# A change to a kernel

A Trainium2 kernel in raw Bass. Each change is traced through the code before it is run; then its result is given, and at the end why.

## The inputs

From the reference program:

~~~python
D_MODEL = 1024
BATCH = 1
SEQ = 512
DEPTH = 1
DEC_BATCH = 8
DEC_SEQ = 1
PAST_LEN = 4096
PAGE_SIZE = 128
CHUNK = 128
A_HEADS = 8
A_HEAD_DIM = D_MODEL // A_HEADS
A_WIDTH = A_HEADS * A_HEAD_DIM
B_HEAD_DIM = 64
B_HEADS = D_MODEL // B_HEAD_DIM
B_WIDTH = B_HEADS * B_HEAD_DIM
W_LORA = 64
A_LORA = 64
G_LORA = 128
SHIFT_WIDTH = 3 * B_WIDTH + W_LORA + A_LORA + G_LORA
OFF_U = 0
OFF_V = A_WIDTH
OFF_SHIFT = 2 * A_WIDTH
OFF_GATE_A = OFF_SHIFT + SHIFT_WIDTH
OFF_GATE_B = OFF_GATE_A + D_MODEL
IN_COLS = OFF_GATE_B + D_MODEL
N_GROUPS = 4
EXPERTS_PER_GROUP = 8
N_EXPERTS = N_GROUPS * EXPERTS_PER_GROUP
TOP_K = 2
D_EXPERT = 256
RMS_EPS = 1e-6
LN_EPS = 1e-5
GN_EPS = 64e-5
kernel_name = 'hybrid_sgu_rwkv7_hmoe_step'
~~~

The reference program's inputs, by name, type and shape:

~~~text
x_prompt: float32 [1, 512, 1024]
x_sample: float32 [8, 1, 1024]
state_wkv: float32 [1, 8, 16, 64, 64]
state_shift: float32 [1, 8, 3328]
norm_mix_w: float32 [1, 1024]
w_in: float32 [1, 1024, 7424]
sgu_ln_w: float32 [1, 8, 128]
sgu_ln_b: float32 [1, 8, 128]
sgu_w_s: float32 [1, 8, 128, 128]
sgu_b: float32 [1, 8, 128]
rwkv_mu: float32 [1, 3328]
w_lora_up: float32 [1, 64, 1024]
w_bias: float32 [1, 1024]
a_lora_up: float32 [1, 64, 1024]
a_bias: float32 [1, 1024]
g_lora_up: float32 [1, 128, 1024]
k_k: float32 [1, 1024]
k_a: float32 [1, 1024]
r_k: float32 [1, 16, 64]
lnx_w: float32 [1, 16, 64]
lnx_b: float32 [1, 16, 64]
proj_a: float32 [1, 1024, 1024]
proj_b: float32 [1, 1024, 1024]
w_out: float32 [1, 1024, 1024]
norm_ffn_w: float32 [1, 1024]
router_group: float32 [1, 1024, 4]
router_group_bias: float32 [1, 4]
router_expert: float32 [1, 1024, 32]
router_expert_bias: float32 [1, 32]
moe_w_gate: float32 [1, 32, 1024, 256]
moe_w_up: float32 [1, 32, 1024, 256]
moe_w_down: float32 [1, 32, 256, 1024]
norm_final_w: float32 [1024]
~~~

## The kernel

This version passes the check below. Parts that the changes do not touch are left out, as marked.

~~~python
import math
from contextlib import ExitStack
import concourse.bass as bass
from concourse import mybir
F32 = mybir.dt.float32
I32 = mybir.dt.int32
ALU = mybir.AluOpType
ACT = mybir.ActivationFunctionType
AX = mybir.AxisListType
P = 128
D = 1024
NK = D // P
TP = 512
TS = 8
T = TP + TS
TH = T // 2
NT = TP // P
HD = 64
NP = D // P
# ... lines 20 to 23 left out
LEVELS = (2, 4, 8, 16, 32)
OFF_V = D
OFF_SHIFT = 2 * D
SHIFT = 3 * D + 256
NSH = SHIFT // P
OFF_GA = OFF_SHIFT + SHIFT
# ... lines 30 to 34 left out
CAP = P // 2
SLOTS = 7
SPARE = 26 % SLOTS
EXTRA = 2 * T // CAP
DECAY = -math.exp(-0.5)
RMS_EPS, LN_EPS, GN_EPS = 1e-6, 1e-5, 64e-5
# ... lines 41 to 46 stand in the diff
    def did(self, ins):
        ins.then_inc(self.sem, 1)
        self.n += 1
# ... lines 50 to 55 stand in the diff
    bits = y.bitcast(I32)
    step.did(eng.tensor_scalar(bits, x.bitcast(I32), -0.5, float(0x5f3759df), ALU.mult, ALU.add))
    step.wait()
    for _ in range(3):
        step.did(eng.tensor_tensor(t, y, y, ALU.mult))
        step.wait()
        step.did(eng.scalar_tensor_tensor(out=t, in0=t, scalar=-0.5, in1=x, op0=ALU.mult, op1=ALU.mult))
        step.wait()
        step.did(eng.scalar_tensor_tensor(out=y, in0=t, scalar=1.5, in1=y, op0=ALU.add, op1=ALU.mult))
        step.wait()
def halves(ap):
    return ap[:, :, 0:TH]
def split(ap):
    return ap.rearrange("p (a t) -> p a t", a=2)
def vec(m, name):
    start, rows = VEC[name]
    return m.vecs[:, start:start + rows]
def open_phase(nc):
    ctx, sems = ExitStack(), []
    def sem(name):
        sems.append(nc.alloc_semaphore(name))
        return sems[-1]
    def close():
        nc.clear_and_free_semaphores(sems)
        nc.all_engine_barrier()
    ctx.callback(close)
    return ctx, (lambda n, s, d=F32: ctx.enter_context(nc.sbuf_tensor(n, s, d))), \
        (lambda n, s, d=F32: ctx.enter_context(nc.psum_tensor(n, s, d))), sem
def constants(eng, m, step, s_ident, wide):
    def select(view, op, base, pattern, cm, fill):
        step.wait()
        step.did(eng.affine_select(out=view, in_=view, compare_op=op, fill=fill, base=base,
                                   pattern=pattern, channel_multiplier=cm))
# ... lines 89 to 95 left out
    step.wait()
    eng.sem_inc(s_ident, 1)
    step.wait()
# ... lines 99 to 101 left out
    for half in range(2):
        rows = m.causal[HD * half:HD * (half + 1), :]
        select(rows[:, 0:CH], ALU.is_gt, 0, [[1, CH]], -1, 0.0)
        select(rows[:, CH:P], ALU.is_ge, 0, [[1, CH]], -1, 0.0)
    for n, b in enumerate((1,) + LEVELS):
        above = n == 0
        part = wide[:, n, :].rearrange("p (a two b) -> p a two b", two=2, b=b)[:, :, 1 if above else 0, :]
        step.wait()
        step.did(eng.memset(part, 1.0))
        select(part, ALU.is_ge, 0 if above else -b, [[-2 * b, P // (2 * b)], [0, b]], 1, 0.0)
        select(part, ALU.is_ge, b - 1 if above else 2 * b - 1, [[2 * b, P // (2 * b)], [0, b]], -1, 0.0)
        select(wide[:, n, :], ALU.not_equal, 0, [[-1, P]], 1, 1.0)
    step.wait()
    for half in range(2):
        own = slice(HD * half, HD * (half + 1))
# ... lines 117 to 205 stand in the diff
    step.wait()
    step.did(eng.scalar_tensor_tensor(out=out, in0=diff[:, :], scalar=mu, in1=cols[:, 1:T + 1],
                                      op0=ALU.mult, op1=ALU.add))
    step.wait()
def project(eng, out, weights, xT):
    for h in range(2):
        for k in range(NK):
            last = eng.matmul(out[:, h, 0:TH], weights[:, k, :], xT[:, k, h * TH:(h + 1) * TH],
                              start=(k == 0), stop=(k == NK - 1))
# ... lines 215 to 289 stand in the diff
        lw = sb("rk_lw", [P, 2, P])
        cols = [sb(f"rk_cols{j}", [P, T + 1]) for j in range(3)]
        diff = sb("rk_diff", [P, T])
        rate = sb("rk_rate", [P, T])
        tw = sb("rk_tw", [P, T])
        ta = sb("rk_ta", [P, T])
        kk2 = sb("rk_kk2", [P, T])
        rkk = sb("rk_rkk", [P, T])
# ... lines 298 to 303 stand in the diff
        s_w = [sem("r_w0"), sem("r_w1")]
        names = ("step", "proj", "cols", "zw", "za", "tw", "ta", "ss", "bo", "ss_read", "bo_read",
                 "kk", "kk2", "rkk", "r_used", "k_used", "v_used", "lw_used", "rate_used", "ln", "rn")
        (s_step, s_proj, s_cols, s_zw, s_za, s_tw, s_ta, s_ss, s_bo, s_ss_read, s_bo_read, s_kk, s_kk2,
# ... lines 308 to 316 stand in the diff
                       .then_inc(s_w[slot], 16)
                eng.dma_start(lw[0:HD, slot, :], a["w_lora_up"][0, :, bass.ds(pair * P, P)]).then_inc(s_w[slot], 16)
                eng.dma_start(lw[HD:P, slot, :], a["a_lora_up"][0, :, bass.ds(pair * P, P)]).then_inc(s_w[slot], 16)
            for slot in range(2):
                load(slot, slot)
            with eng.Fori(1, NP // 2) as i:
                for slot in range(2):
                    eng.wait_ge(s_proj, i * 6 + (3 * slot - 3))
# ... lines 325 to 330 stand in the diff
                        n = 3 * h + j
                        eng.wait_ge(s_cols, i * 6 + (n + 1))
# ... lines 333 to 338 stand in the diff
                        last.then_inc(s_out, 1)
                    eng.wait_ge(s_w[h], i * 80 + 80)
                    proj(0)
                    z(slice(0, HD), s_zw, s_bo_read, h + 1)
                    proj(1)
                    z(slice(HD, P), s_za, s_tw, h + 1)
# ... lines 345 to 347 left out
                    for half in range(2):
                        last = eng.matmul(pss[:, half, 0:TH], m.headones[:, :], kk2[:, half * TH:(half + 1) * TH],
                                          start=True, stop=True)
                    last.then_inc(s_ss, 1)
                    eng.wait_ge(s_rkk, i * 2 + h + 1)
                    eng.wait_ge(s_ta, i * 2 + h + 1)
                    for half in range(2):
                        last = eng.matmul(psz[:, half, 0:TH], m.headones[:, :], rkk[:, half * TH:(half + 1) * TH],
                                          start=True, stop=True)
# ... lines 357 to 362 stand in the diff
                    def copy_cols(j):
                        eng.wait_ge(s_proj, i * 6 + (3 * h + j + 1))
                        eng.wait_ge(used[j], i * 2 + h + 1)
                        eng.activation(split(cols[j][:, 1:T + 1]), halves(psp[(3 * h + j) % 2]), ACT.Copy).then_inc(s_cols, 1)
                    def half_tanh(out, sem_in, free, bias, sem_out):
                        eng.wait_ge(sem_in, i * 2 + h + 1)
                        eng.wait_ge(free, i * 2 + h + 1)
                        eng.activation(split(out[:, :]), halves(psz), ACT.Tanh, scale=0.5,
                                       bias=m.half_bias[:, bias, bass.ds(i * 2 + h, 1)]).then_inc(sem_out, 1)
                    copy_cols(0)
                    half_tanh(tw, s_zw, s_lw_used, 0, s_tw)
                    copy_cols(1)
                    half_tanh(ta, s_za, s_rate_used, 1, s_ta)
                    eng.wait_ge(s_kk, i * 2 + h + 1)
                    eng.activation(kk2[:, :], m.kk[:, bass.ds(i * 2 + h, 1), :].rearrange("p a t -> p (a t)"),
                                   ACT.Square).then_inc(s_kk2, 1)
                    copy_cols(2)
                    eng.wait_ge(s_ss_read, i * 2 + h + 2)
                    eng.activation(norm[:, :], norm[:, :], ACT.Ln).then_inc(s_ln, 1)
                    eng.wait_ge(s_ln, i * 2 + h + 1)
# ... lines 383 to 388 stand in the diff
            step.did(eng.memset(m.cum[:, :, :].rearrange("p n (c t) -> p n c t", t=CH + 1)[:, :, :, 0:1], 0.0))
            step.did(eng.memset(carry[:, :, :], 1.0))
            step.wait()
            step.did(eng.memset(carry[:, :, 0:1], 0.0))
            step.wait()
            first = step.n
            for s in used + [s_lw_used, s_rate_used, s_ss_read, s_bo_read]:
                eng.sem_inc(s, 1)
            with eng.Fori(0, NP // 2) as i:
                body = Steps(eng, s_step, i * RKV_STEPS + first)
                for h in range(2):
# ... lines 400 to 402 left out
                    def col(name, add=0):
                        return m.vecs[:, bass.ds(pair + (VEC[name][0] + add), 1)]
                    def shifted(j, out):
                        eng.wait_ge(s_cols, i * 6 + (3 * h + j + 3))
                        prev = m.shift_prev[:, bass.ds(pair + j * NP, 1), :].rearrange("p a t -> p (a t)")
                        shift_mix(eng, body, m, cols[j], diff, out, col("rwkv_mu", j * NP), prev)
                        last = m.shift_last[:, :, bass.ds(pair + j * NP, 1)].rearrange("p t a -> p (t a)")
                        eng.tensor_copy(last, cols[j][:, TP:T + 1]).then_inc(used[j], 1)
# ... lines 411 to 417 left out
                    body.wait()
# ... lines 419 to 421 left out
                    eng.tensor_scalar(at(m.kk), kx[:, :], col("k_k"), None, ALU.mult).then_inc(s_kk, 1)
# ... lines 423 to 427 left out
                    body.wait()
                    body.did(eng.tensor_scalar(rate[:, :], rate[:, :], -1.0, col("k_a"), ALU.add, ALU.mult))
                    body.wait()
                    body.did(eng.scalar_tensor_tensor(out=at(m.k), in0=rate[:, :], scalar=1.0, in1=kx[:, :],
                                                      op0=ALU.add, op1=ALU.mult))
                    body.wait()
# ... lines 434 to 437 left out
                    eng.tensor_scalar(split(norm[:, :]), halves(pss), 1e-24, None, ALU.max).then_inc(s_ss_read, 1)
                    eng.wait_ge(s_bo, pair + 1)
                    eng.tensor_tensor(split(at(m.bonus)), halves(psz), split(at(m.v)), ALU.mult).then_inc(s_bo_read, 1)
# ... lines 441 to 445 left out
def load_uv(eng, m, a, slot, h):
    for n, off in enumerate((OFF_V, 0)):
        eng.dma_start(m.w_uv[:, slot, n], w_cols(a["w_in"], slice(h * P + off, h * P + off + P))).then_inc(m.s_uv[slot], 16)
def phase_chunks(nc, m, a):
    ctx, sb, ps, sem = open_phase(nc)
    with ctx:
# ... lines 452 to 462 left out
        st = sb("ck_st", [P, NP, HD])
        sh = m.lora_in[0:3 * NSH, 0:3 * P].rearrange("r (n c) -> r n c", n=3)
        sto = m.kk_flat[0:HD, 0:NP * P].rearrange("i (n c) -> i n c", c=P)
        bank = [[m.psv[:, 0], m.psv[:, 1], ps("ck_b02", [P, 512]), ps("ck_b03", [P, 512])],
                [ps(f"ck_b1{n}", [P, 512]) for n in range(4)]]
        s_step, s_zero, s_px, s_pi, s_ar, s_bk, s_fin, s_sto, s_out = \
            (sem("k_" + n) for n in ("step", "zero", "px", "pi", "ar", "bk", "fin", "sto", "out"))
        s_lw, s_sv, s_sh, s_sv_e, s_sh_e = (sem("k_" + n) for n in ("lw", "sv", "sh", "sv_e", "sh_e"))
        def pair_sems(name):
            return [sem(f"k_{name}{g}") for g in range(G)]
        s_eo, s_tb, s_zt, s_w, s_x, s_z, s_rhs, s_u, s_y, s_s = \
            (pair_sems(n) for n in ("eo", "tb", "zt", "w", "x", "z", "rhs", "u", "y", "s"))
        s_mb, s_lk, s_nb, s_bkt, s_v_e, s_x1, s_z1, s_w_e, s_x_e, s_z_e, s_rh_e, s_u_e, s_y_e, s_st, s_s0 = \
# ... lines 476 to 478 left out
        block = ctx.enter_context(nc.Block())
# ... lines 480 to 483 left out
        def b64(ap, at=0):
# ... lines 485 to 500 left out
        def b_k_rows(eng, c, rows):
            at = tokens(c)
            others = hi if rows == lo else lo
            eng.tensor_tensor(bk[rows, :, rows], m.br[rows, :, at], pi[rows, :, :], ALU.mult).then_inc(s_bk, 1)
            eng.tensor_tensor(bk[rows, :, others], m.k[rows, :, at], pi[rows, :, :], ALU.mult).then_inc(s_bk, 1)
        @block.tensor
        def _(eng):
# ... lines 508 to 522 left out
            def turn_x(c, g):
                eng.wait_ge(s_x1[g], c + 1)
                eng.wait_ge(s_mb[g], c + 1)
                for n, p, own, other in heads(g):
                    last = eng.matmul(b64(bank[g][0])[own, n, :], X[own, p, :], m.ident[own, own], start=True, stop=True)
                last.then_inc(s_zt[g], 1)
            def turn_bk_v(c, g):
                b = bank[g]
                if c:
                    eng.wait_ge(s_st[g], c)
# ... lines 533 to 542 left out
            def level(c, lv):
                for g in range(G):
# ... lines 545 to 552 left out
                    last.then_inc(s_w[g], 1)
                for g in range(G):
# ... lines 555 to 567 left out
                    new_x.then_inc(s_x[g], 1)
# ... lines 569 to 632 left out
            project(eng, m.psv, m.w_uv[:, 0, 0], m.xT).then_inc(m.s_v0, 1)
            for g in range(G):
                eng.wait_ge(s_st[g], NC)
# ... lines 636 to 639 left out
        def _(eng):
            def exponentials(c):
                eng.wait_ge(s_bk, c * 4)
                eng.activation(pi[:, :, :], running(c, 1, CH + 1), ACT.Exp, scale=-1.0).then_inc(s_pi, 1)
# ... lines 644 to 648 left out
            for n, t in ((0, m.r), (2, m.k), (3, m.v), (4, m.kk), (5, m.br)):
                eng.activation(V[:, n, :].rearrange("p (b n) -> p b n", b=TS), t[:, :, TP:T].rearrange("p n b -> p b n"),
                               ACT.Copy).then_inc(s_lw, 1)
# ... lines 652 to 657 left out
            for c in range(NC):
                for g in range(G):
                    eng.wait_ge(s_zt[g], c + 1)
                    eng.activation(Z[:, grp(g), :], b64(bank[g][0]), ACT.Copy).then_inc(s_z1[g], 1)
                for g in range(G):
                    if c:
                        eng.wait_ge(s_st[g], c)
                        eng.wait_ge(s_y[g], c)
                        eng.activation(wv[lo, grp(g), 0, :], st[lo, grp(g), :], ACT.Copy).then_inc(s_s0[g], 1)
                for g in range(G):
                    b = bank[g]
                    eng.wait_ge(s_tb[g], c + 1)
                    eng.activation(bkt[:, grp(g), :], b4(b[2]), ACT.Copy).then_inc(s_bkt[g], 1)
                    if g == 1:
                        eng.activation(wv[hi, grp(g), 0, :], b64(b[3])[hi], ACT.Copy).then_inc(s_v_e[g], 1)
                        eng.activation(wv[lo, grp(g), 1, :], b64(b[3])[lo], ACT.Copy).then_inc(s_v_e[g], 1)
                for lv in range(NL):
                    if lv < NL - 1:
                        for g in range(G):
                            eng.wait_ge(s_z[g], c * (NL - 1) + lv + 1)
                            eng.activation(Z[:, grp(g), :], b64(bank[g][2]), ACT.Copy).then_inc(s_z_e[g], 1)
                    for g in range(G):
                        eng.wait_ge(s_x[g], c * NL + lv + 1)
# ... lines 681 to 695 left out
        def _(eng):
# ... lines 697 to 765 left out
        def _(eng):
# ... lines 767 to 803 left out
        def _(eng):
            for h in range(2):
                load_uv(eng, m, a, h, h)
            eng.wait_ge(s_sh_e, 1)
            eng.dma_start(a["new_shift_prompt"][0, 0].rearrange("(c p) -> c p", p=P), sh[0:NSH, 0, :]).then_inc(s_out, 16)
            eng.dma_start(a["new_shift_sample"][0, 0:2].rearrange("t (c p) -> (t c) p", p=P), sh[NSH:3 * NSH, 0, :]).then_inc(s_out, 16)
            for n in range(1, 3):
                eng.dma_start(a["new_shift_sample"][0, 3 * n - 1:3 * n + 2].rearrange("t (c p) -> (t c) p", p=P), sh[:, n, :])\
                   .then_inc(s_out, 16)
            eng.wait_ge(s_sto, G)
            eng.dma_start(a["new_wkv_prompt"][0, 0].rearrange("(n e) i j -> i n e j", e=2),
                          sto[:, :, :].rearrange("i n (e j) -> i n e j", e=2)).then_inc(m.s_wkv, 16)
            eng.wait_ge(s_out, 64)
def phase_gating(nc, m, a):
    ctx, sb, ps, sem = open_phase(nc)
    with ctx:
# ... lines 820 to 827 left out
        st = sb("uv_st", [P, NT + 1, 6])
        mv = sb("uv_mv", [P, NT + 1, 2])
        rstd = sb("uv_rstd", [P, NT + 1])
        var = sb("uv_var", [P, NT + 1])
        half = sb("uv_half", [P, NT + 1])
        pause = sb("uv_pause", [P, 1])
        gate = sb("uv_gate", [P, T])
        psv = m.psv
        psu = ps("uv_psu", [P, 2, 512])
        pst = ps("uv_pst", [P, 512])
        psx = ps("uv_psx", [P, 512])
        psw = ps("uv_psw", [P, 512])
        pss = ps("uv_pss", [P, 512])
        (s_row, s_pv, s_pu, s_gv, s_gu, s_t, s_ve, s_rs, s_vn, s_sp, s_ya, s_step, s_zero, s_vns, s_cv) = \
            (sem("u_" + n) for n in ("row", "pv", "pu", "gv", "gu", "t", "ve", "rs", "vn", "sp", "ya", "step", "zero",
                                     "vns", "cv"))
        block = ctx.enter_context(nc.Block())
        row = lambda ap: ap.rearrange("l h d -> l (h d)").partition_broadcast(P).rearrange("p l d -> p (l d)")
        @block.sync
        def _(eng):
            for t, src in ((lnw, a["sgu_ln_w"]), (lnb, a["sgu_ln_b"]), (sbias, a["sgu_b"])):
                eng.dma_start(t[:, :], row(src)).then_inc(s_row, 16)
            for h in range(2, NP):
                eng.wait_ge(s_pu, h - 1)
                load_uv(eng, m, a, h % 2, h)
            eng.wait_ge(m.s_wkv, 16)
            for e in range(2):
                eng.dma_start(m.S[HD * e:HD * (e + 1)],
                              a["state_wkv"][0].rearrange("b (n e) i j -> e (b n) i j", e=2)[e]).then_inc(m.s_S, 16)
            for n in range(4):
                load_merge(eng, m, a, n)
            eng.wait_ge(s_vns, NP)
            eng.dma_start(a["new_chunk_v_sample"].rearrange("l b t h d -> (l b t) (h d)"), vns[:, :]).then_inc(s_cv, 16)
            eng.wait_ge(s_cv, 16)
        @block.tensor
        def _(eng):
# ... lines 864 to 891 left out
        def _(eng):
            eng.sem_inc(s_gv, 1)
            eng.sem_inc(s_gu, 1)
            def gelu_v(h):
                if h:
                    eng.wait_ge(s_pv, h)
                else:
                    eng.wait_ge(m.s_v0, 1)
                eng.activation(split(gv[:, :]), halves(psv), ACT.Gelu_apprx_tanh).then_inc(s_gv, 1)
            gelu_v(0)
            for h in range(NP):
                eng.wait_ge(s_pu, h + 1)
                eng.wait_ge(s_ya, h + 1)
                eng.activation(split(gu[:, :]), halves(psu), ACT.Gelu_apprx_tanh).then_inc(s_gu, 1)
                if h < NP - 1:
                    gelu_v(h + 1)
        @block.vector
        def _(eng):
# ... lines 910 to 914 left out
            with eng.Fori(0, NP // 2) as i:
                body = Steps(eng, s_step, i * GATING_STEPS)
                for x in range(2):
# ... lines 918 to 920 left out
                    for c in range(NT + 1):
                        n = P if c < NT else TS
                        src = pst[:, c * P:(c + 1) * P] if c < NT else psx[0:TS, 0:P]
# ... lines 924 to 933 left out
                    for c in range(NT + 1):
                        n = P if c < NT else TS
                        src = pst[:, c * P:(c + 1) * P] if c < NT else psx[0:TS, 0:P]
# ... lines 937 to 968 left out
def phase_merge(nc, m, a):
    ctx, sb, ps, sem = open_phase(nc)
    with ctx:
# ... lines 972 to 974 left out
        sq = sb("mg_sq", [P, 2, TP])
# ... lines 976 to 987 left out
        psp = ps("mg_psp", [P, 2, 512])
        psl = ps("mg_psl", [P, 2, 512])
        psn = [ps(f"mg_psn{n}", [P, 512]) for n in range(2)]
        (s_gl, s_pg, s_g, s_pp, s_mg, s_m, s_yc, s_sq, s_v, s_var, s_l, s_og, s_ln, s_rs, s_yb, s_step) = \
            (sem("m_" + n) for n in ("gl", "pg", "g", "pp", "mg", "m", "yc", "sq", "v", "var", "l", "og", "ln", "rs",
                                     "yb", "step"))
        (s_ys, s_yst, s_ysr, s_ms, s_ycs, s_sqs, s_vs, s_vars, s_lns, s_rss, s_ybs, s_pool, s_sdone, s_cv) = \
# ... lines 995 to 1002 left out
        block = ctx.enter_context(nc.Block())
# ... lines 1004 to 1008 left out
        def _(eng):
            eng.dma_start(gl[:, :], a["g_lora_up"][0]).then_inc(s_gl, 16)
            eng.dma_start(m.gf[:, :], a["norm_ffn_w"].partition_broadcast(P).rearrange("p l d -> p (l d)")).then_inc(m.s_rt, 16)
            for name, cols in (("group", slice(0, NG)), ("expert", slice(NG, NG + NE))):
                eng.dma_start(m.rt[:, :, cols], a["router_" + name][0].rearrange("(k p) c -> p k c", p=P)).then_inc(m.s_rt, 16)
                eng.dma_start(m.rb[:, cols], a[f"router_{name}_bias"].partition_broadcast(P).rearrange("p l d -> p (l d)"))\
                   .then_inc(m.s_rt, 16)
            for n in range(4, 2 * NP):
                if n == 15:
                    eng.wait_ge(s_sdone, 1)
                    for e in range(2):
                        eng.dma_start(a["new_wkv_sample"][0].rearrange("b (n e) i j -> e (b n) i j", e=2)[e],
                                      m.S[HD * e:HD * (e + 1)]).then_inc(s_cv, 16)
                    eng.dma_start(m.w_lo[:, :].rearrange("p (k c) -> p k c", c=D),
                                  a["w_out"][0, 0:NK // 2 * P].rearrange("(k p) c -> p k c", p=P)).then_inc(m.s_w_out, 16)
                eng.wait_ge(s_pp, n - 3)
                load_merge(eng, m, a, n)
            eng.wait_ge(s_cv, 32)
        @block.tensor
        def _(eng):
# ... lines 1029 to 1071 left out
        def _(eng):
# ... lines 1073 to 1101 left out
        def _(eng):
# ... lines 1103 to 1179 left out
        def _(eng):
            eng.wait_ge(s_ybs, 1)
            step = Steps(eng, s_pool)
            def do(ins):
                step.did(ins)
                step.wait()
            step.did(eng.tensor_tensor(m.S[:, :, :], m.S[:, :, :], over_i(wd), ALU.mult))
            do(eng.tensor_tensor(T1, over_j(sa[:, :]), over_i(b), ALU.mult))
            do(eng.tensor_tensor(m.S[:, :, :], m.S[:, :, :], T1, ALU.add))
            do(eng.tensor_tensor(T1, over_j(v), over_i(k), ALU.mult))
            eng.tensor_tensor(m.S[:, :, :], m.S[:, :, :], T1, ALU.add).then_inc(s_sdone, 1)
def load_gate_up(eng, m, a, x, expert):
    for n, src in enumerate((a["moe_w_gate"], a["moe_w_up"])):
# ... lines 1193 to 1199 left out
def phase_tail(nc, m, a):
    ctx, sb, ps, sem = open_phase(nc)
    NTT = NT + 1
    NL = NG + NE
    with ctx:
# ... lines 1205 to 1210 left out
        ms = sb("tl_ms", [P, NTT])
        rstd = sb("tl_rstd", [P, NTT])
        half = sb("tl_half", [P, NTT])
# ... lines 1214 to 1249 left out
        psr, psl = psC[:, 0, :], psC[:, 1, :]
# ... lines 1251 to 1284 left out
        s_x = [sem(f"o_in{j}") for j in range(NTT)]
# ... lines 1286 to 1290 left out
        s_io, s_mb, s_rank, s_slot, s_tot, s_listed, s_need, s_over, s_listed_x, s_d, s_e, s_exp, s_passes = \
# ... lines 1292 to 1295 left out
        (s_list, s_list_x, s_t, s_xgT, s_gu, s_sg, s_h, s_ht, s_hte, s_down, s_yo, s_now, s_gate, s_gu_free, s_d_free) = \
# ... lines 1297 to 1303 left out
        at = {j: i for i, j in enumerate(order)}
# ... lines 1305 to 1315 left out
        def _(eng):
# ... lines 1317 to 1372 left out
        def _(eng):
# ... lines 1374 to 1424 left out
        def _(eng):
# ... lines 1426 to 1622 left out
        def _(eng):
# ... lines 1624 to 1694 left out
            flat = lambda ps2: ps2.rearrange("p h c -> p (h c)")
# ... lines 1696 to 1710 left out
        def _(eng):
# ... lines 1712 to 1732 left out
            def stats(first, last):
                cols = slice(first, last)
# ... lines 1735 to 1737 left out
            def weighted(j):
                n = size[j]
                eng.wait_ge(s_x2, nth_of[j])
                eng.tensor_tensor(xn[0:n, j, :].rearrange("s (k p) -> s p k", p=P), x2(j).rearrange("s (p k) -> s p k", k=NK),
                                  gf[0:n, :].rearrange("s (p k) -> s p k", k=NK), ALU.mult).then_inc(s_xn, 1)
            def choose(group):
                first, count = at[group[0]], len(group)
# ... lines 1745 to 1751 left out
                step.wait()
                eng.wait_ge(s_lg, first + count)
# ... lines 1754 to 1771 left out
                step.wait()
# ... lines 1773 to 1781 left out
            def place(first, last):
# ... lines 1783 to 1786 left out
                step.wait()
# ... lines 1788 to 1794 left out
                step.wait()
# ... lines 1796 to 1814 left out
            eng.wait_ge(s_sq, 3)
# ... lines 1816 to 1831 left out
            step.wait()
# ... lines 1833 to 1835 left out
            eng.tensor_tensor(top[:, 1, :], top[:, 1, :], top[:, 0, :], ALU.subtract).then_inc(s_e, 1)
# ... lines 1837 to 1839 left out
            step.wait()
            eng.sem_inc(s_list, 1)
# ... lines 1842 to 1850 left out
            def result_block(k):
# ... lines 1852 to 1855 left out
                if k == 26:
                    eng.sem_inc(s_d_free, 1)
# ... lines 1858 to 1863 left out
            def extras():
                shift = CAP.bit_length() - 1
# ... lines 1866 to 1875 left out
                eng.sem_inc(s_passes, 1)
            def overflow_lists():
                shift = CAP.bit_length() - 1
# ... lines 1879 to 1897 left out
                eng.sem_inc(s_over, 1)
            def extra_indices():
# ... lines 1900 to 1905 left out
                step.wait()
                do(eng.tensor_scalar(xidx[:, 0:EXTRA], xidx[:, 0:EXTRA], -1 - PITCH, None, ALU.bitwise_and))
                eng.tensor_copy(gidx[:, NE // 2:NE // 2 + 1], xidx[:, 0:1]).then_inc(s_list_x, 1)
            eng.wait_ge(s_t, 1)
            rows(0)
            weights()
            for k in range(NE):
                eng.wait_ge(s_sg, k + 1)
                product(k % 2, slot_rs[:, k:k + 1])
                if k % 2 == 0:
                    eng.wait_ge(s_t, k // 2 + 2)
# ... lines 1917 to 1929 left out
            step.wait()
            eng.sem_inc(s_diag, 1)
            n = passes(eng)
            with eng.Fori(0, n) as q:
# ... lines 1934 to 1942 left out
                eng.sem_inc(s_d_free, 1)
                eng.wait_ge(s_t, q + (NE // 2 + 2))
# ... lines 1945 to 1956 left out
            def scaled(i, src, dst, gain):
# ... lines 1958 to 1962 left out
            def root(first, last):
                cols = slice(first, last)
                eng.wait_ge(s_fsq, last)
                do(eng.tensor_scalar(fms[:, cols], fms[:, cols], 1.0 / D, RMS_EPS, ALU.mult, ALU.add))
                rsqrt(eng, step, rstd[:, cols], fms[:, cols], half[:, cols])
# ... lines 1968 to 1987 left out
def build(nc, a):
    m = Memory()
    m.flat = {name: a[name].rearrange("l h d -> (l h d)" if name in ("r_k", "lnx_w", "lnx_b") else "l d -> (l d)")
              for name in VEC_NAMES}
# ... lines 1992 to 1994 left out
    def scope(side="left"):
        ctx = ExitStack()
        return ctx, lambda name, shape, dt=F32: ctx.enter_context(nc.sbuf_tensor(name, shape, dt, side=side))
    whole, sb = scope()
    with whole:
        m.s_merge = [whole.enter_context(nc.semaphore(f"s_merge{x}")) for x in range(4)]
        m.s_uv = [whole.enter_context(nc.semaphore(f"s_uv{x}")) for x in range(2)]
        m.s_S = whole.enter_context(nc.semaphore("s_S"))
        m.s_v0 = whole.enter_context(nc.semaphore("s_v0"))
        m.s_wkv = whole.enter_context(nc.semaphore("s_wkv"))
        m.s_rt = whole.enter_context(nc.semaphore("s_rt"))
        m.s_w_out = whole.enter_context(nc.semaphore("s_w_out"))
        m.s_gate_up = [whole.enter_context(nc.semaphore(f"s_gate_up{x}")) for x in range(SLOTS)]
        m.s_down = [whole.enter_context(nc.semaphore(f"s_down{x}")) for x in range(SLOTS)]
        m.ident, m.below, m.ones = (sb(n, [P, P]) for n in ("ident", "below", "ones"))
        m.vecs = sb("vecs", [P, NVEC])
# ... lines 2011 to 2013 left out
        wide = m.wide = [sb(n, [P, NK * T]) for n in ("xT", "bonus_all", "r_all")]
        m.xT, m.bonus, m.r = (t.rearrange("p (k t) -> p k t", t=T) for t in wide)
        m.wgu = [t[:, 0:NK * 2 * DE].rearrange("p (n k f) -> p n k f", n=2, f=DE) for t in wide]
        mixer, sb = scope()
        with mixer:
            m.headones, m.causal = (sb(n, [P, P]) for n in ("headones", "causal"))
            m.ident2 = sb("ident2", [P, CH])
            m.levels = sb("levels", [P, 1 + len(LEVELS), CH])
            m.shift_prev = sb("shift_prev", [P, NSH, TS])
            m.shift_last = sb("shift_last", [P, TS + 1, NSH])
            m.half_bias = sb("half_bias", [P, 2, NP])
            m.lw_sample = sb("lw_sample", [P, NP, TS])
            m.lora_in = sb("lora_in", [P, T])
            m.gate_in = sb("gate_in", [P, T])
            m.sv = sb("sv", [P, 6, HD])
            m.wst = sb("wst", [P, NP, P])
# ... lines 2030 to 2043 stand in the diff
                m.psv = across.enter_context(nc.psum_tensor("psv", [P, 2, 512], F32))
                phase_chunks(nc, m, a)
            m.ya = mixer.enter_context(nc.sbuf_tensor("ya", [P, NP, T], F32))
            m.S = mixer.enter_context(nc.sbuf_tensor("S", [P, HD, HD], F32))
            m.w_merge = mixer.enter_context(nc.sbuf_tensor("w_merge", [P, 4, 2, NK, P], F32))
# ... lines 2049 to 2054 left out
            m.rt = right("rt", [P, NK, NG + NE])
            m.rb = right("rb", [P, NG + NE])
            m.gf = right("gf", [P, D])
            m.w_lo = right("w_lo", [P, NK // 2 * D])
            m.w_out_lo = m.w_lo[:, :].rearrange("p (k c) -> p k c", c=D)
            phase_merge(nc, m, a)
        late, sb = scope()
# ... lines 2062 to 2082 left out
~~~

## The check

Each version is built for the chip and then run in the instruction-level simulator with its race detector on. The run must end, and the outputs must be finite and agree with the reference within bounds. A version can fail by a data race, a semaphore race, a deadlock, NaN or inf, wrong values, a read of memory that it has not written, or a refusal by the build. The simulator fills memory that was never written with NaN and refuses most reads of bytes that still belong to an earlier tile.

## Change 1, to the kernel above

~~~diff
--- before.py
+++ after.py
@@ -41,6 +41,8 @@
 VEC_NAMES = ("norm_mix_w", "w_bias", "a_bias", "k_k", "k_a", "r_k", "lnx_w", "lnx_b", "norm_ffn_w", "rwkv_mu")
 VEC = {name: (n * NP, NSH if name == "rwkv_mu" else NP) for n, name in enumerate(VEC_NAMES)}
 NVEC = (len(VEC_NAMES) - 1) * NP + NSH
+NVEC_ACT = 5
+SHIFT_ROWS = TS * NSH // 2
 class Steps:
     def __init__(self, eng, sem, base=0):
         self.eng, self.sem, self.n, self.base = eng, sem, 0, base
@@ -50,6 +52,7 @@
     def wait(self):
         self.eng.wait_ge(self.sem, self.base + self.n)
 RSQRT_STEPS = 1 + 3 * 3
+ROOT_STEPS = 2 * RSQRT_STEPS
 RKV_STEPS = 2 * (3 * 3 + 2 + 3 + 2)
 GATING_STEPS = 2 * ((NT + 1) + (NT + 1) + RSQRT_STEPS + NT + 3 + 2)
 def rsqrt(eng, step, y, x, t):
@@ -117,89 +120,6 @@
         step.did(eng.tensor_copy(m.levels[own, :, :], wide[own, :, own]))
         step.did(eng.tensor_copy(m.ident2[own, :], m.ident[own, own]))
     step.wait()
-def phase_tokens(nc, m, a):
-    ctx, sb, ps, sem = open_phase(nc)
-    with ctx:
-        x = sb("x_tok", [P, NT + 1, D])
-        sq = sb("x_sq", [P, D])
-        rows = sb("vec_rows", [P, P])
-        shift_rows = sb("shift_rows", [TS, SHIFT])
-        ms = sb("x_ms", [P, NT + 1])
-        rstd = sb("x_rstd", [P, NT + 1])
-        half = sb("x_half", [P, NT + 1])
-        wide = sb("wide_levels", [P, 1 + len(LEVELS), P])
-        psx = ps("ps_x", [P, 4, 512])
-        psv = ps("ps_v", [P, 512])
-        pss = ps("ps_s", [P, 512])
-        s_x = [sem(f"t_x{j}") for j in range(NT + 1)]
-        s_vec, s_shift, s_sq, s_ms, s_rstd, s_scaled, s_xt, s_xe, s_zero = \
-            (sem("t_" + n) for n in ("vec", "shift", "sq", "ms", "rstd", "scaled", "xt", "xe", "zero"))
-        s_vt, s_ve, s_st, s_se = (sem("t_" + n) for n in ("vt", "ve", "st", "se"))
-        s_ident, s_const = sem("t_ident"), sem("t_const")
-        block = ctx.enter_context(nc.Block())
-        @block.gpsimd
-        def _(eng):
-            constants(eng, m, Steps(eng, s_const), s_ident, wide)
-        @block.sync
-        def _(eng):
-            for j in range(NT):
-                eng.dma_start(x[:, j, :], a["x_prompt"][0, j * P:(j + 1) * P, :]).then_inc(s_x[j], 16)
-            eng.dma_start(x[0:TS, NT, :], a["x_sample"][:, 0, :]).then_inc(s_x[NT], 16)
-        @block.scalar
-        def _(eng):
-            for name, (start, n) in VEC.items():
-                ap = m.flat[name]
-                eng.dma_start(rows[start:start + n, :], ap.rearrange("(r c) -> r c", c=P)).then_inc(s_vec, 16)
-            eng.dma_start(shift_rows[:, :], a["state_shift"][0]).then_inc(s_shift, 16)
-            eng.wait_ge(s_zero, 1)
-            for j in range(NT + 1):
-                n = P if j < NT else TS
-                eng.wait_ge(s_x[j], 16)
-                if j:
-                    eng.wait_ge(s_sq, j)
-                eng.activation(sq[0:n, :], x[0:n, j, :], ACT.Square, accum_out=ms[0:n, j:j + 1]).then_inc(s_sq, 1)
-        @block.vector
-        def _(eng):
-            eng.memset(ms[:, :], 1.0).then_inc(s_zero, 1)
-            eng.wait_ge(s_vt, 1)
-            eng.tensor_copy(m.vecs[:, :], psv[:, 0:NVEC]).then_inc(s_ve, 1)
-            eng.wait_ge(s_st, 1)
-            eng.tensor_copy(m.shift_prev[:, :, :], pss[:, 0:NSH * TS].rearrange("p (c t) -> p c t", t=TS)).then_inc(s_se, 1)
-            eng.wait_ge(s_sq, NT + 1)
-            eng.tensor_scalar(ms[:, :], ms[:, :], 1.0 / D, RMS_EPS, ALU.mult, ALU.add).then_inc(s_ms, 1)
-            eng.wait_ge(s_ms, 1)
-            rsqrt(eng, Steps(eng, s_rstd), rstd[:, :], ms[:, :], half[:, :])
-            for j in range(NT + 1):
-                n = P if j < NT else TS
-                eng.tensor_scalar(x[0:n, j, :], x[0:n, j, :], rstd[0:n, j:j + 1], None, ALU.mult).then_inc(s_scaled, 1)
-            eng.wait_ge(s_ve, 1)
-            for j in range(NT + 1):
-                n = P if j < NT else TS
-                for h in range(2):
-                    eng.wait_ge(s_xt, 2 * j + h + 1)
-                    w = vec(m, "norm_mix_w")[:, 4 * h:4 * h + 4].unsqueeze(2).to_broadcast([P, 4, n])
-                    src = psx[:, 2 * (j % 2) + h, 0:4 * n].rearrange("p (k t) -> p k t", t=n)
-                    eng.tensor_tensor(m.xT[:, 4 * h:4 * h + 4, j * P:j * P + n], src, w, ALU.mult).then_inc(s_xe, 1)
-        @block.tensor
-        def _(eng):
-            eng.wait_ge(s_ident, 1)
-            eng.wait_ge(s_vec, 16 * len(VEC))
-            eng.transpose(psv[:, 0:NVEC], rows[0:NVEC, :], m.ident[0:NVEC, 0:NVEC]).then_inc(s_vt, 1)
-            eng.wait_ge(s_shift, 16)
-            for c in range(NSH):
-                last = eng.transpose(pss[:, c * TS:(c + 1) * TS], shift_rows[:, c * P:(c + 1) * P], m.ident[0:TS, 0:TS])
-            last.then_inc(s_st, 1)
-            for j in range(NT + 1):
-                n = P if j < NT else TS
-                eng.wait_ge(s_scaled, j + 1)
-                for h in range(2):
-                    if j >= 2:
-                        eng.wait_ge(s_xe, 2 * (j - 2) + h + 1)
-                    for k in range(4):
-                        kk = 4 * h + k
-                        last = eng.transpose(psx[:, 2 * (j % 2) + h, k * n:(k + 1) * n], x[0:n, j, kk * P:(kk + 1) * P],
-                                             m.ident[0:n, 0:n])
-                    last.then_inc(s_xt, 1)
 def shift_mix(eng, step, m, cols, diff, out, mu, prev):
     step.did(eng.tensor_tensor(diff[:, 0:TP], cols[:, 0:TP], cols[:, 1:TP + 1], ALU.subtract))
     step.did(eng.tensor_tensor(diff[:, TP:T], prev, cols[:, TP + 1:T + 1], ALU.subtract))
@@ -215,75 +135,7 @@
     return last
 def w_cols(w_in, at):
     return w_in[0, :, at].rearrange("(k p) c -> p k c", p=P)
-def phase_lora_inputs(nc, m, a):
-    ctx, sb, ps, sem = open_phase(nc)
-    with ctx:
-        w = sb("lw_w", [P, 2, NK, P])
-        diff = sb("lw_diff", [P, T])
-        xs = sb("lw_xs", [P, 2, T])
-        cols = sb("lw_cols", [P, 2, T + 1])
-        ws = sb("sw_ws", [P, NP, P])
-        psp = ps("lw_ps", [P, 2, 2, 512])
-        psw = ps("sw_ps", [P, 2, 512])
-        ps0 = ps("sw_ps0", [P, 512])
-        s_ws, s_wm, s_wt, s_we = (sem("w_" + n) for n in ("ws", "wm", "t", "e"))
-        s_w = [sem("l_w0"), sem("l_w1")]
-        s_p, s_e, s_step, s_xs, s_t = (sem("l_" + n) for n in ("p", "e", "step", "xs", "t"))
-        block = ctx.enter_context(nc.Block())
-        @block.sync
-        def _(eng):
-            for n in range(2):
-                at = OFF_SHIFT + 3 * D + n * P
-                eng.dma_start(w[:, n], w_cols(a["w_in"], slice(at, at + P))).then_inc(s_w[n], 16)
-            eng.dma_start(ws[:, :, :], a["sgu_w_s"][0].rearrange("h t s -> t h s")).then_inc(s_ws, 16)
-        @block.gpsimd
-        def _(eng):
-            eng.wait_ge(s_ws, 16)
-            eng.affine_select(out=ws[:, :, :], in_=ws[:, :, :], compare_op=ALU.is_ge, fill=0.0, base=0,
-                              pattern=[[0, NP], [-1, P]], channel_multiplier=1).then_inc(s_wm, 1)
-        @block.tensor
-        def _(eng):
-            for n in range(2):
-                eng.wait_ge(s_w[n], 16)
-                project(eng, psp[:, n], w[:, n], m.xT).then_inc(s_p, 1)
-            eng.wait_ge(s_wm, 1)
-            for h in range(NP):
-                last = eng.transpose(psw[:, h // 4, (h % 4) * P:(h % 4 + 1) * P], ws[:, h, :], m.ident[:, :])
-            last.then_inc(s_wt, 1)
-            eng.wait_ge(s_we, 1)
-            eng.matmul(ps0[:, 0:NP], m.ones[0:1, :], m.wst[0:1, :, 0], start=True, stop=True).then_inc(s_wt, 1)
-        @block.scalar
-        def _(eng):
-            for n in range(2):
-                eng.wait_ge(s_p, n + 1)
-                eng.activation(split(cols[:, n, 1:T + 1]), halves(psp[:, n]), ACT.Copy).then_inc(s_e, 1)
-            eng.wait_ge(s_xs, 1)
-            eng.activation(m.lora_in[0:HD, :], xs[0:HD, 0, :], ACT.Tanh)
-            eng.activation(m.lora_in[HD:P, :], xs[HD:P, 0, :], ACT.Copy)
-            eng.wait_ge(s_xs, 2)
-            eng.activation(m.gate_in[:, :], xs[:, 1, :], ACT.Tanh, scale=0.5).then_inc(s_t, 1)
-        @block.vector
-        def _(eng):
-            step = Steps(eng, s_step)
-            step.did(eng.memset(cols[:, :, 0:1], 0.0))
-            step.did(eng.tensor_scalar(m.half_bias[:, 0, :], vec(m, "w_bias"), 0.5, None, ALU.mult))
-            step.did(eng.tensor_scalar(m.half_bias[:, 1, :], vec(m, "a_bias"), 0.5, None, ALU.mult))
-            step.wait()
-            for n in range(2):
-                eng.wait_ge(s_e, n + 1)
-                c = 3 * NP + n
-                shift_mix(eng, step, m, cols[:, n], diff, xs[:, n, :], vec(m, "rwkv_mu")[:, c:c + 1], m.shift_prev[:, c, :])
-                step.did(eng.tensor_copy(m.shift_last[:, :, c], cols[:, n, TP:T + 1]))
-                step.wait()
-                eng.sem_inc(s_xs, 1)
-            eng.wait_ge(s_t, 1)
-            step.did(eng.tensor_scalar(m.gate_in[:, :], m.gate_in[:, :], 0.5, 0.5, ALU.mult, ALU.add))
-            eng.wait_ge(s_wt, 1)
-            eng.tensor_copy(m.wst[:, :, :].rearrange("p (a h) t -> p a h t", a=2),
-                            psw[:, :, :].rearrange("p a (h t) -> p a h t", t=P)).then_inc(s_we, 1)
-            eng.wait_ge(s_wt, 2)
-            eng.tensor_copy(m.w00[:, :], ps0[:, 0:NP])
-def phase_rkv(nc, m, a):
+def phase_inputs(nc, m, a):
     ctx, sb, ps, sem = open_phase(nc)
     with ctx:
         w = sb("rk_w", [P, 2, 3, NK, P])
@@ -298,6 +150,19 @@
         kx = sb("rk_kx", [P, T])
         norm = sb("rk_norm", [P, T])
         carry = sb("rk_carry", [P, NC, CH + 1])
+        ms = sb("x_ms", [P, NT + 1])
+        rstd = sb("x_rstd", [P, NT + 1])
+        half = sb("x_half", [P, NT + 1])
+        x_tile = [m.wide[1][0:P, j * D:(j + 1) * D] for j in range(NT)] + [m.wide[2][0:TS, 0:D]]
+        sq = m.wide[2][:, D:2 * D]
+        rows = m.k_flat[:, 0:P]
+        shift_rows = m.k_flat[0:SHIFT_ROWS, P:3 * P].rearrange("r (n c) -> r n c", n=2)
+        wide = m.k_flat[:, 3 * P:(4 + len(LEVELS)) * P].rearrange("p (n c) -> p n c", c=P)
+        lora_w = m.v_flat[:, 0:2 * NK * P].rearrange("p (n k c) -> p n k c", n=2, c=P)
+        ws = m.v_flat[:, 2 * NK * P:(2 * NK + NP) * P].rearrange("p (h s) -> p h s", s=P)
+        xs = m.br_flat[:, 0:2 * T].rearrange("p (n t) -> p n t", n=2)
+        xcols = m.br_flat[:, 2 * T:4 * T + 2].rearrange("p (n t) -> p n t", n=2)
+        xdiff = m.br_flat[:, 4 * T + 2:5 * T + 2]
         psp = [ps(f"rk_ps{n}", [P, 2, 512]) for n in range(2)]
         psz = ps("rk_psz", [P, 2, 512])
         pss = ps("rk_pss", [P, 2, 512])
@@ -308,9 +173,40 @@
          s_rkk, s_r_used, s_k_used, s_v_used, s_lw_used, s_rate_used, s_ln, s_rn) = \
             (sem("r_" + n) for n in names)
         used = [s_r_used, s_k_used, s_v_used]
+        psx = [psp[0][:, 0], psp[0][:, 1], psp[1][:, 0], psp[1][:, 1]]
+        psl = [psz, pss]
+        psv, pst, psw, ps0 = pss[:, 0], pss[:, 1], psp[0], psz[:, 0, TH:TH + NP]
+        s_x = [sem(f"t_x{j}") for j in range(NT + 1)]
+        s_vec, s_sq, s_ms, s_rstd, s_scaled, s_xt, s_xe, s_zero, s_table, s_vt, s_ve, s_shift, s_ident, s_const = \
+            (sem("t_" + n) for n in ("vec", "sq", "ms", "rstd", "scaled", "xt", "xe", "zero", "table", "vt", "ve", "shift",
+                                     "ident", "const"))
+        s_lora = sem("l_in")
+        s_lora_w = [sem("l_w0"), sem("l_w1")]
+        s_lp, s_le, s_lstep, s_xs, s_lt = (sem("l_" + n) for n in ("p", "e", "step", "xs", "t"))
+        s_ws, s_wm, s_wt, s_we = (sem("w_" + n) for n in ("ws", "wm", "t", "e"))
+        def load_vec(eng, name):
+            start, n = VEC[name]
+            eng.dma_start(rows[start:start + n, :], m.flat[name].rearrange("(r c) -> r c", c=P)).then_inc(s_vec, 16)
         block = ctx.enter_context(nc.Block())
+        @block.gpsimd
+        def _(eng):
+            constants(eng, m, Steps(eng, s_const), s_ident, wide)
+            eng.wait_ge(s_ws, 16)
+            eng.affine_select(out=ws[:, :, :], in_=ws[:, :, :], compare_op=ALU.is_ge, fill=0.0, base=0,
+                              pattern=[[0, NP], [-1, P]], channel_multiplier=1).then_inc(s_wm, 1)
+            eng.wait_ge(s_lt, 1)
+            eng.tensor_scalar(m.gate_in[:, :], m.gate_in[:, :], 0.5, 0.5, ALU.mult, ALU.add).then_inc(s_lt, 1)
         @block.sync
         def _(eng):
+            for j in range(NT):
+                eng.dma_start(x_tile[j], a["x_prompt"][0, j * P:(j + 1) * P, :]).then_inc(s_x[j], 16)
+            eng.dma_start(x_tile[NT], a["x_sample"][:, 0, :]).then_inc(s_x[NT], 16)
+            for name in VEC_NAMES[NVEC_ACT:]:
+                load_vec(eng, name)
+            for n in range(2):
+                at = OFF_SHIFT + 3 * D + n * P
+                eng.dma_start(lora_w[:, n], w_cols(a["w_in"], slice(at, at + P))).then_inc(s_lora_w[n], 16)
+            eng.dma_start(ws[:, :, :], a["sgu_w_s"][0].rearrange("h t s -> t h s")).then_inc(s_ws, 16)
             def load(slot, pair):
                 for j in range(3):
                     eng.dma_start(w[:, slot, j], w_cols(a["w_in"], bass.ds(pair * P + (OFF_SHIFT + j * D), P)))\
@@ -325,6 +221,45 @@
                     load(slot, i * 2 + slot)
         @block.tensor
         def _(eng):
+            def turn_x(j):
+                n = P if j < NT else TS
+                eng.wait_ge(s_scaled, j + 1)
+                for h in range(2):
+                    if j >= 2:
+                        eng.wait_ge(s_xe, 2 * (j - 2) + h + 1)
+                    for k in range(4):
+                        kk = 4 * h + k
+                        last = eng.transpose(psx[2 * (j % 2) + h][:, k * n:(k + 1) * n], x_tile[j][:, kk * P:(kk + 1) * P],
+                                             m.ident[0:n, 0:n])
+                    last.then_inc(s_xt, 1)
+            eng.wait_ge(s_ident, 1)
+            eng.wait_ge(s_vec, 16 * len(VEC))
+            eng.transpose(psv[:, 0:NVEC], rows[0:NVEC, :], m.ident[0:NVEC, 0:NVEC]).then_inc(s_vt, 1)
+            eng.wait_ge(s_shift, 16)
+            for n in range(2):
+                last = eng.transpose(pst[:, n * SHIFT_ROWS:(n + 1) * SHIFT_ROWS], shift_rows[:, n, :],
+                                     m.ident[0:SHIFT_ROWS, 0:SHIFT_ROWS])
+            last.then_inc(s_vt, 1)
+            for j in range(NT + 1):
+                turn_x(j)
+            for n in range(2):
+                eng.wait_ge(s_lora_w[n], 16)
+                if n:
+                    eng.wait_ge(s_ve, 2)
+                for h in range(2):
+                    eng.wait_ge(s_xe, 2 * NT + 2 if h else 2 * NT - 2)
+                    for k in range(NK):
+                        last = eng.matmul(psl[n][:, h, 0:TH], lora_w[:, n, k, :], m.xT[:, k, h * TH:(h + 1) * TH],
+                                          start=(k == 0), stop=(k == NK - 1))
+                last.then_inc(s_lp, 1)
+                if n == 0:
+                    eng.wait_ge(s_wm, 1)
+                    for h in range(NP):
+                        last = eng.transpose(psw[:, h // 4, (h % 4) * P:(h % 4 + 1) * P], ws[:, h, :], m.ident[:, :])
+                    last.then_inc(s_wt, 1)
+            eng.wait_ge(s_we, 1)
+            eng.wait_ge(s_le, 1)
+            eng.matmul(ps0, m.ones[0:1, :], m.wst[0:1, :, 0], start=True, stop=True).then_inc(s_wt, 1)
             with eng.Fori(0, NP // 2) as i:
                 for h in range(2):
                     def proj(j):
@@ -333,6 +268,7 @@
                         project(eng, psp[n % 2], w[:, h, j], m.xT).then_inc(s_proj, 1)
                     def z(rows, s_out, s_free, v):
                         eng.wait_ge(s_free, i * 2 + v)
+                        eng.wait_ge(s_lora, 2)
                         for half in range(2):
                             last = eng.matmul(psz[:, half, 0:TH], lw[rows, h, :], m.lora_in[rows, half * TH:(half + 1) * TH],
                                               start=True, stop=True)
@@ -357,6 +293,33 @@
                     last.then_inc(s_bo, 1)
         @block.scalar
         def _(eng):
+            eng.wait_ge(s_zero, 1)
+            eng.activation(half[:, :], ms[:, :], ACT.Square).then_inc(s_table, 1)
+            for name in VEC_NAMES[0:NVEC_ACT]:
+                load_vec(eng, name)
+            eng.dma_start(shift_rows[:, :, :], a["state_shift"][0].rearrange("t (c p) -> (t c) p", p=P)
+                          .rearrange("(n r) p -> r n p", r=SHIFT_ROWS)).then_inc(s_shift, 16)
+            for j in range(NT + 1):
+                n = P if j < NT else TS
+                eng.wait_ge(s_x[j], 16)
+                if j:
+                    eng.wait_ge(s_sq, j)
+                else:
+                    eng.wait_ge(s_table, 1)
+                eng.activation(sq[0:n, :], x_tile[j], ACT.Square, accum_out=ms[0:n, j:j + 1]).then_inc(s_sq, 1)
+            eng.wait_ge(s_rstd, ROOT_STEPS)
+            for j in range(2, NT + 1):
+                n = P if j < NT else TS
+                eng.activation(x_tile[j], x_tile[j], ACT.Copy, scale=rstd[0:n, j:j + 1]).then_inc(s_scaled, 1)
+            for n in range(2):
+                eng.wait_ge(s_lp, n + 1)
+                eng.activation(split(xcols[:, n, 1:T + 1]), halves(psl[n]), ACT.Copy).then_inc(s_le, 1)
+                eng.wait_ge(s_xs, n + 1)
+                if n == 0:
+                    eng.activation(m.lora_in[0:HD, :], xs[0:HD, 0, :], ACT.Tanh).then_inc(s_lora, 1)
+                    eng.activation(m.lora_in[HD:P, :], xs[HD:P, 0, :], ACT.Copy).then_inc(s_lora, 1)
+                else:
+                    eng.activation(m.gate_in[:, :], xs[:, 1, :], ACT.Tanh, scale=0.5).then_inc(s_lt, 1)
             eng.sem_inc(s_cols, 2)
             with eng.Fori(0, NP // 2) as i:
                 for h in range(2):
@@ -383,6 +346,55 @@
                     eng.activation(norm[:, :], norm[:, :], ACT.Exp, scale=-0.5).then_inc(s_rn, 1)
         @block.vector
         def _(eng):
+            def root(first, last):
+                at = slice(first, last)
+                eng.wait_ge(s_sq, last)
+                eng.tensor_scalar(ms[:, at], ms[:, at], 1.0 / D, RMS_EPS, ALU.mult, ALU.add).then_inc(s_ms, 1)
+                eng.wait_ge(s_ms, 2 if first else 1)
+                rsqrt(eng, Steps(eng, s_rstd, RSQRT_STEPS if first else 0), rstd[:, at], ms[:, at], half[:, at])
+            def columns(j):
+                n = P if j < NT else TS
+                for h in range(2):
+                    eng.wait_ge(s_xt, 2 * j + h + 1)
+                    w = vec(m, "norm_mix_w")[:, 4 * h:4 * h + 4].unsqueeze(2).to_broadcast([P, 4, n])
+                    src = psx[2 * (j % 2) + h][:, 0:4 * n].rearrange("p (k t) -> p k t", t=n)
+                    eng.tensor_tensor(m.xT[:, 4 * h:4 * h + 4, j * P:j * P + n], src, w, ALU.mult).then_inc(s_xe, 1)
+            eng.memset(ms[:, :], 1.0).then_inc(s_zero, 1)
+            eng.wait_ge(s_table, 1)
+            root(0, 2)
+            for j in range(2):
+                eng.tensor_scalar(x_tile[j], x_tile[j], rstd[:, j:j + 1], None, ALU.mult).then_inc(s_scaled, 1)
+            eng.wait_ge(s_vt, 1)
+            eng.tensor_copy(m.vecs[:, :], psv[:, 0:NVEC]).then_inc(s_ve, 1)
+            root(2, NT + 1)
+            eng.wait_ge(s_ve, 1)
+            columns(0)
+            columns(1)
+            eng.wait_ge(s_vt, 2)
+            eng.tensor_copy(m.shift_prev[:, :, :].rearrange("p c t -> p t c"),
+                            pst[:, 0:2 * SHIFT_ROWS].rearrange("p (t c) -> p t c", t=TS)).then_inc(s_ve, 1)
+            for j in range(2, NT + 1):
+                columns(j)
+            step = Steps(eng, s_lstep)
+            step.did(eng.memset(xcols[:, :, 0:1], 0.0))
+            step.did(eng.tensor_scalar(m.half_bias[:, 0, :], vec(m, "w_bias"), 0.5, None, ALU.mult))
+            step.did(eng.tensor_scalar(m.half_bias[:, 1, :], vec(m, "a_bias"), 0.5, None, ALU.mult))
+            step.wait()
+            eng.wait_ge(s_ve, 2)
+            for n in range(2):
+                eng.wait_ge(s_le, n + 1)
+                c = 3 * NP + n
+                shift_mix(eng, step, m, xcols[:, n], xdiff, xs[:, n, :], vec(m, "rwkv_mu")[:, c:c + 1], m.shift_prev[:, c, :])
+                step.did(eng.tensor_copy(m.shift_last[:, :, c], xcols[:, n, TP:T + 1]))
+                step.wait()
+                eng.sem_inc(s_xs, 1)
+                if n == 0:
+                    eng.wait_ge(s_wt, 1)
+                    eng.tensor_copy(m.wst[:, :, :].rearrange("p (a h) t -> p a h t", a=2),
+                                    psw[:, :, :].rearrange("p a (h t) -> p a h t", t=P)).then_inc(s_we, 1)
+            eng.wait_ge(s_wt, 2)
+            step.did(eng.tensor_copy(m.w00[:, :], ps0))
+            step.wait()
             step = Steps(eng, s_step)
             for c in cols:
                 step.did(eng.memset(c[:, 0:1], 0.0))
@@ -2030,14 +2042,11 @@
             m.w00 = sb("w00", [P, NP])
             rwkv, sb = scope()
             with rwkv:
-                m.k = sb("k_all", [P, NP, T])
-                m.kk_flat = sb("kk_all", [P, NP * T])
-                m.kk = m.kk_flat.rearrange("p (n t) -> p n t", t=T)
-                m.br, m.v = (sb(n + "_all", [P, NP, T]) for n in ("br", "v"))
+                m.k_flat, m.kk_flat, m.br_flat, m.v_flat = (sb(n + "_all", [P, NP * T]) for n in ("k", "kk", "br", "v"))
+                m.k, m.kk, m.br, m.v = (t.rearrange("p (n t) -> p n t", t=T)
+                                        for t in (m.k_flat, m.kk_flat, m.br_flat, m.v_flat))
                 m.cum = sb("cum_all", [P, NP, NC * (CH + 1)])
-                phase_tokens(nc, m, a)
-                phase_lora_inputs(nc, m, a)
-                phase_rkv(nc, m, a)
+                phase_inputs(nc, m, a)
                 early, right = scope("right")
                 m.w_uv = right("w_uv", [P, 2, 2, NK, P])
                 across = ExitStack()
~~~

### Trace

1. Hunks in order.
 - Constants: `NVEC_ACT = 5`, `SHIFT_ROWS = TS * NSH // 2` = 8·26/2 = 104.
 - `ROOT_STEPS = 2 * RSQRT_STEPS` = 20.
 - `phase_tokens` and `phase_lora_inputs` removed as phases; `phase_rkv` becomes `phase_inputs`.
 - New small tiles `ms`, `rstd`, `half`; scratch views in `m.wide[1]`, `m.wide[2]`, `m.k_flat`, `m.v_flat`, `m.br_flat`.
 - PSUM aliases: `psx` over `psp`, `psl = [psz, pss]`, `psv`/`pst` over `pss`, `psw = psp[0]`, `ps0` in `psz`.
 - New semaphores; `load_vec`; a gpsimd block; sync loads; PE, ACT and DVE preambles before the pair loops.
 - `z` gains `eng.wait_ge(s_lora, 2)`.
 - `build`: flat tensors for k, kk, br, v; one phase call in place of three.

2. View sizes. Each flat tensor has 8·520 = 4160 columns. `x_tile` 0..3 end at 4096. `x_tile[4]` is `wide[2][0:8, 0:1024]`, and `sq` takes 1024..2047. In `k_flat`: `rows` 0..127, `shift_rows` 128..383, `wide` 384..1151 (6 blocks of 128). In `v_flat`: `lora_w` 0..2047, `ws` 2048..3071. In `br_flat`: `xs` 0..1039, `xcols` 1040..2081 (2·521), `xdiff` 2082..2601. No overlaps and nothing out of bounds. SBUF growth over the old rkv phase is three 5-column tiles. PSUM is 4 + 2 + 2 = 8 banks, all existing tensors.

3. Vector rows. `s_vec` is now raised from two queues: five loads on ACT and five on sync. Could the PE wait be met early? It is `16 * len(VEC)` = 160, the sum of all ten, so only all of them satisfy it. NVEC = 9·8 + 26 = 98 rows, and exactly those are transposed.

4. Shift state. The source `(t c) p` has 208 rows, split `(n r)` with r = 104, giving [104, 2, 128], the shape of `shift_rows`. Two transposes put row n·104+r in that column of `pst`, so the column is t·26+c. The copy views it as `(t c)` and writes `shift_prev` through `p c t -> p t c`. The indices agree; `s_shift` 16 precedes the transposes.

5. `ms` and `half`. DVE memsets `ms` (`s_zero` 1); ACT waits, squares `ms` into `half` (`s_table` 1). DVE waits `s_table` before `root` touches either, and ACT waits it before the first accumulate. `root(0, 2)` waits `s_sq` 2 and rewrites columns 0..1; ACT meanwhile writes columns 2..4. `root(2, 5)` waits `s_sq` 5, `s_ms` 2 and uses base 10. `rsqrt` does 1 + 9 = 10 steps, so `s_rstd` ends at 20 = `ROOT_STEPS`. Partitions 8..127 of column 4 keep 1.0, so no NaN appears.

6. `s_scaled` has two incrementing engines. Can ACT's increment for tile 2 satisfy `wait_ge(s_scaled, 1)` meant for tile 0? ACT first waits `s_rstd` 20. DVE issues the two scalings before the copy of `m.vecs` and the second `root`, and the last of those increments comes later in DVE's queue. The Trainium skill's PSUM page calls the ScalarE and VectorE queues strict FIFO, and `s_rstd` counts completions. Thus both DVE increments precede ACT's three. The scalings on DVE read `rstd` after `rsqrt`'s final `step.wait()` and overwrite tiles that ACT has squared (`s_sq` 2).

7. ACT's in-place `ACT.Copy, scale=rstd[0:n, j:j + 1]`: is a [P,1] scale legal? The Trainium skill's ScalarE page gives scale as an immediate or a per-partition pointer, and n matches the tile's partitions.

8. `psx` trips. j=0 uses psp[0] banks 0, 1; j=1 psp[1]; j=2 psp[0] after `s_xe` 1 and 2; j=4 after `s_xe` 5 and 6. `columns(j)` waits `s_xt` 2j+h+1. `columns(0)` stands behind `root(2, 5)`, which needs ACT's squares; ACT's squares need the loads and, through `s_zero` and `s_table`, DVE's memset of `ms`, which waits for nothing. PE's `turn_x(2)` needs `columns(0)`. No cycle.

9. LoRA projection reading `xT` early. n=0, h=0 waits `s_xe` 2·4−2 = 6, hence tiles 0..2, tokens 0..383, and reads 0..259. DVE may be writing 384 and up: other bytes. h=1 waits 10, everything. n=1 writes `pss` after `s_ve` 2, so both `psv` and `pst` have been read. DVE reads `psv` in bank 0 while PE may write `pst` in bank 1: different banks, no collision.

10. `psw = psp[0]`. Its transposes come after `s_xe` 10 and `s_wm`. DVE copies it (`s_we` 1), PE waits `s_we` before `ps0` and before `proj(0)` in the loop. `ps0` is columns 260..267 of the `psz` bank 0; PE waits `s_le` 1, so ACT has read `psl[0]`. DVE copies `ps0`, `step.wait()`, and only afterwards raises `s_bo_read`, for which the first `z` waits with value 1. `pss` was read by ACT with `s_le` 2, which DVE awaits before raising `s_ss_read`. The lines 345 to 347 that would show PE's own wait before writing `pss` are left out, but that matmul also depends on `kk2`, and `kk2` comes from DVE work after `s_le` 2.

11. Preamble deadlock check. PE: lp 1, `psw`, lp 2, then `s_we`. ACT: le 1, `s_xs` 1, lora_in, lp 2, le 2, `s_xs` 2. DVE: le 1, mix, xs 1, `s_wt` 1, wst copy, le 2, mix, xs 2, `s_wt` 2. Each wait has its producer earlier in another queue; it runs through.

12. Constants used without a phase barrier. `m.ident`: `s_ident`. `m.headones` and `m.ones` are built by gpsimd's `constants`, which ends in `step.wait()`; then `affine_select` raises `s_wm`, awaited by PE before `ps0` and the loop. `m.half_bias`: DVE waits for it before `s_xs`, ACT waits `s_xs`. `m.lora_in`: two increments, `s_lora` 2 in `z`. `m.gate_in`: ACT raises `s_lt` to 1, gpsimd waits 1 and rewrites SBUF; its readers are later phases, past the barrier of `close`.

13. Loop outputs overwriting scratch. `m.k` over `rows`, `shift_rows`, `wide`: DVE has waited `s_vt` 2 and `s_wt` 1, the latter behind `s_wm` and so behind all of `constants`. `m.v` over `lora_w`, `ws`: `s_le` 2 and `s_wt` 1. `m.r` and `m.bonus` over x and `sq`: `s_xt` 10, `s_sq` 5. `m.br` over `xs`: could pair 1 (520..1039) overwrite `xs[:, 1]` before ACT's gate tanh has read it? The `sem_inc(s_cols, 2)` alone does not prove completion, but DVE's first wait is `s_cols` ≥ 3, which needs a completed `copy_cols`, later in ACT's FIFO. Ordered.

14. Names. `half` becomes a tile while the tensor function has `for half in range(2)`; there it is local and the tile is unused. The scalar function only reads it. In vector, `root` reads it; the printed vector lines do not rebind it, and several are left out. `rows` is a parameter only inside `z`. The second `Steps(eng, s_step)` restarts at 0 on its own semaphore, so `first` is unaffected.

15. Weighing. No fault follows. The riskiest new accesses are the two-engine `s_scaled` and the reuse of `br_flat`; `eng.wait_ge(s_rstd, ROOT_STEPS)` and the first `s_cols` wait of 3 close them, given in-order completion per engine. The forecast is a pass.

Verdict before the run: it passes the check (chance of passing: 87 in 100).

### Result

The version passed the check. It also gave the right result on a Trainium2 chip.

## Why change 1 passed

A near version failed with a data race:

~~~text
PsumBankConflict: PSUM bank conflict (core 0): DVE READ(rk_pss) and the earlier PE WRITE(rk_pss) both use PSUM bank 6, partitions 0-31, and nothing orders them: the earlier instruction is PE instruction #3 and engine DVE is only synchronized with PE instructions through #1.
Prior Instruction I-238 :  PE Matmult out=[dt.float32@rk_pss_set+232:[[1024, 128], [1, 104]]] in=[dt.float32@ident_set:[[128, 104], [1, 104]], dt.float32@k_all_set+256:[[4160, 104], [1, 128]]] start_tensor_calc=True stop_tensor_calc=True is_transpose=True tile_size=(128, 128) tile_position=(0, 0)  update:S[t_vt]++1
[cut]
~~~

From that version to this one:

~~~diff
--- before.py
+++ after.py
@@ -176,5 +176,5 @@
         psx = [psp[0][:, 0], psp[0][:, 1], psp[1][:, 0], psp[1][:, 1]]
         psl = [psz, pss]
-        psv, psw, ps0 = pss[:, 0], psp[0], psz[:, 0, TH:TH + NP]
+        psv, pst, psw, ps0 = pss[:, 0], pss[:, 1], psp[0], psz[:, 0, TH:TH + NP]
         s_x = [sem(f"t_x{j}") for j in range(NT + 1)]
         s_vec, s_sq, s_ms, s_rstd, s_scaled, s_xt, s_xe, s_zero, s_table, s_vt, s_ve, s_shift, s_ident, s_const = \
@@ -238,5 +238,5 @@
             eng.wait_ge(s_shift, 16)
             for n in range(2):
-                last = eng.transpose(psv[:, P + n * SHIFT_ROWS:P + (n + 1) * SHIFT_ROWS], shift_rows[:, n, :],
+                last = eng.transpose(pst[:, n * SHIFT_ROWS:(n + 1) * SHIFT_ROWS], shift_rows[:, n, :],
                                      m.ident[0:SHIFT_ROWS, 0:SHIFT_ROWS])
             last.then_inc(s_vt, 1)
@@ -373,5 +373,5 @@
             eng.wait_ge(s_vt, 2)
             eng.tensor_copy(m.shift_prev[:, :, :].rearrange("p c t -> p t c"),
-                            psv[:, P:P + 2 * SHIFT_ROWS].rearrange("p (t c) -> p t c", t=TS)).then_inc(s_ve, 1)
+                            pst[:, 0:2 * SHIFT_ROWS].rearrange("p (t c) -> p t c", t=TS)).then_inc(s_ve, 1)
             for j in range(2, NT + 1):
                 columns(j)
~~~

The weakest place is the first DVE copy, `eng.tensor_copy(m.vecs[:, :], psv[:, 0:NVEC])`. It waits only for `s_vt` 1, the vector transpose. PE may still be running the two shift-state transposes, whose increment makes `s_vt` 2. The separation holds through `psv, pst, ... = pss[:, 0], pss[:, 1], ...`: `pss` is [P, 2, 512] fp32, so the copy reads one bank and the transposes write the other. Writing `pss` again for `psl[1]` waits for `s_ve` 2, after both copies.

The near version put the shift rows in `psv[:, P + n * SHIFT_ROWS:...]`. The message shows this: its output starts at 232 = 128 + 104, the n = 1 transpose, on bank 6. DVE was synchronized with PE only through #1, and the write is #3. The DVE reader's line is cut; it is likely the `m.vecs` copy, since the shift copy waits for `s_vt` 2. Disjoint columns do not help.

The deciding rule is in the Trainium skill's PSUM page: two engines on the same bank and quadrant collide whatever columns they use. The message enforces the same rule. The other bank sharing in the preamble is closed by `s_xe`, `s_we` and `s_le`, and DVE's read of `ps0` before the first `z` by `s_bo_read`.

The trace in hindsight. The forecast was right. Step 9 decided it: "different banks, no collision" is the line that separates this version from the near one, though the final step ranked `s_scaled` and `br_flat` as riskier. Step 10 rested on the left-out lines 345 to 347. Step 12 relied on left-out lines for `m.headones` and `m.ones` being built in `constants`, and step 14 on left-out vector lines. The simulator pass settles these doubts for the simulator; the chip run gave the right result there too. The recounted figures hold: 160 for `s_vec`, 20 for `ROOT_STEPS`, 10 for the last `s_xe` wait, columns 520 to 1039 for `xs[:, 1]`.

To carry over. When phases are merged and PSUM tensors are reused as scratch, list each PE write that may follow the increment a reading engine waited for, and compare banks and quadrants, not columns.
